# A change to a kernel

A Trainium2 kernel in raw Bass. Each change is traced through the code before it is run; then its result is given, and at the end why.

## The inputs

From the reference program:

~~~python
D_MODEL = 1024
BATCH = 1
SEQ = 256
DEPTH = 1
CHUNK = 64
Q_BLOCK = 128
HEAD_DIM = 64
D_MIX = D_MODEL
SB_HEADS = 8
SB_WIDTH = SB_HEADS * HEAD_DIM
RW_WIDTH = D_MIX - SB_WIDTH
RW_HEADS = RW_WIDTH // HEAD_DIM
DECAY_LORA = 64
AAA_LORA = 64
GATE_LORA = 128
RW_PROJ = 3 * RW_WIDTH + DECAY_LORA + AAA_LORA + GATE_LORA
PROJ_WIDTH = 3 * SB_WIDTH + RW_PROJ
D_FF = 2816
FFN_HALF = 0.5
RMS_EPS = 1e-6
LNX_EPS = 64e-5
GRID_W = 64
CTX_LEN = 256
EPS = 1e-6
N_HEADS = 8
HEAD_DIM_2 = D_MODEL // 16
QK_W = N_HEADS * 2 * HEAD_DIM_2
V_W = N_HEADS * 2 * HEAD_DIM_2
ATTN_SCALE = HEAD_DIM_2 ** -0.5
ROT_FREQS = HEAD_DIM_2 // 4
ROPE_BASE = 10000.0
LAMBDA_STD = 0.1
F_GROUPS = 4
F_GROUP_DIM = D_MODEL // 8
F_W = F_GROUPS * F_GROUP_DIM
Q_OFF = 0
K_OFF = Q_OFF + QK_W
V_OFF = K_OFF + QK_W
F_OFF = V_OFF + V_W
GA_OFF = F_OFF + F_W
GF_OFF = GA_OFF + D_MODEL
PROJ_W = GF_OFF + D_MODEL
N_GROUPS = 4
EXPERTS_PER_GROUP = 4
N_EXPERTS = N_GROUPS * EXPERTS_PER_GROUP
def setup_inputs(seed=0):
    out = dict(first_inputs(seed))
    for name, value in second_inputs(seed + 1).items():
        if name != "x":
            out[name + "_2"] = value
    return out
def setup_inputs(seed=0):
    import zlib
    import numpy as np
    out = dict(_drawn_inputs(seed))
    spreads = {}
    factors = {'sb_q_norm': 3.624,
     'sb_k_norm': 3.914,
     'rw_w2': 5.597,
     'rw_a0': 3.681,
     'rw_k_k': 4.615,
     'rw_k_a': 3.308,
     'rw_ln_w': 3.91,
     'rw_ln_b': 8.0,
     'norm_ffn2': 3.319,
     'b_mod_2': 3.524,
     'norm1_g_2': 8.0,
     'norm2_g_2': 6.545,
     'lam_q1_2': 64.0,
     'lam_k1_2': 64.0,
     'lam_q2_2': 5.192,
     'lam_k2_2': 4.702,
     'subln_g_2': 8.0,
     'b_router_group_2': 8.0,
     'b_router_expert_2': 8.0,
     'final_g_2': 8.106}
    for name, (base, spread) in spreads.items():
        noise = np.random.default_rng([zlib.crc32(name.encode()), seed]).standard_normal(out[name].shape)
        drawn = base * np.exp(spread * noise) if base else spread * noise
        out[name] = __import__('jax').numpy.asarray(drawn.astype(out[name].dtype))
    for name, factor in factors.items():
        out[name] = (out[name] * factor).astype(out[name].dtype)
    return out
~~~

## The kernel

This version passes the check below. Parts that the changes do not touch are left out, as marked.

~~~python
from contextlib import ExitStack
import numpy as np
import concourse.bass as bass
from concourse import mybir
P = 128
F32 = mybir.dt.float32
F32R = mybir.dt.float32r
U32 = mybir.dt.uint32
ACT = mybir.ActivationFunctionType
ALU = mybir.AluOpType
AX_X = mybir.AxisListType.X
T = 256
# ... lines 13 to 17 left out
HD = 64
CH = 64
# ... lines 20 to 39 left out
def constant_table():
# ... lines 41 to 50 left out
    strict = (i[:, None] < i[None, :]) * 1.0
# ... lines 52 to 69 left out
    kn = 2 * np.pi * (np.outer(tok, tok) % T) / T
# ... lines 71 to 116 left out
def build(nc, a, out):
    ctx = ExitStack()
    with ctx:
# ... lines 120 to 140 left out
        for what, count, tags in (("ss", 2, ("n1", "n2", "n3", "ctx", "n4", "n5", "n6")),
                                  ("root", 2, ("n1", "n2", "n3", "ctx", "n4", "n5", "n6")),
                                  ("scaled", 2, ("n1", "n2", "n3", "ctx", "n4", "n5")),
                                  ("turned", 4, ("n1", "n2", "n3", "ctx", "n4", "n5")),
                                  ("cols_a", 4, ("ctx", "n4", "n5")),
                                  ("cols_v", 4, ("ctx", "n4", "n5")),
# ... lines 147 to 151 left out
        for group, events in shared.items():
# ... lines 153 to 156 left out
        def S(name):
            group = base.get(name, (name, 0))[0]
            if group not in sems:
                sems[group] = ctx.enter_context(nc.semaphore(group))
            return sems[group]
        def W(name, n):
            before = base.get(name, (name, 0))[1]
            return S(name), n + before if before else n
        def sb(name, shape):
            return ctx.enter_context(nc.sbuf_tensor(name, shape, F32))
# ... lines 167 to 180 left out
        ps = ctx.enter_context(nc.psum_tensor("ps", [P, 8, 512], F32))
        def C(name):
            at, n = CONSTS[name]
            return cst[:, at:at + n]
        def V(name, i=0):
            at, _ = VEC_AT[name]
            return vec[:, at + i:at + i + 1]
        def A(blk, n=1024, off=0):
            return arena[:, blk * 1024 + off:blk * 1024 + off + n]
# ... lines 190 to 193 left out
        ident, ones, head_mean = C("ident"), C("ones"), C("head_mean")
        def slot(n):
            return ring[:, (n % RING) * SLOT:(n % RING + 1) * SLOT]
        def cols(n):
# ... lines 198 to 280 left out
        kk, sq, kf = tiles(13), tiles(14), tiles(15)
        arz = A(16, 4096).rearrange("p (q k c j n) -> p q k c j n", q=2, k=4, c=NCH, j=2)
        b_bar, k_bar, bonus = tiles(20), tiles(21), tiles(22)
        vz = A(0, 2048).rearrange("p (q t n) -> p q t n", q=2, t=TT)
        b_tok = A(13).rearrange("p (t n) -> p t n", t=TT)
        k_tok = A(10).rearrange("p (t n) -> p t n", t=TT)
        ab_t, rb_t, ak_t, rk_t = (A(j).rearrange("p (i n) -> p i n", n=CH) for j in (6, 7, 8, 9))
# ... lines 288 to 295 stand in the diff
            return ap.rearrange("p (b two n) -> p b two n", two=2, n=2 ** level)[:, :, odd, :]
        def blocks_of_8(ap, level, odd):
            return ap.rearrange("p i (b two n) -> p i b two n", two=2, n=2 ** level)[:, :, :, odd, :]
        level_a = [A(j).rearrange("p (i n) -> p i n", n=CH) for j in (20, 21)]
        rhs_z, u_z = (A(j).rearrange("p (q n) -> p q n", q=2) for j in (20, 21))
# ... lines 301 to 330 left out
        past = CONSTS["causal"][0] + P
# ... lines 332 to 348 left out
        EPS_COL, LNX_COL = C("eps")[:, 0:1], C("eps")[:, 1:2]
        def banks(b0):
            return ps[:, b0:b0 + 2, :].rearrange("p b (f n) -> p (b f) n", f=2)
# ... lines 352 to 361 left out
        def _(sp):
# ... lines 363 to 390 left out
            for i in range(24):
                vec_, part = divmod(i, 4)
# ... lines 393 to 411 left out
            def expert_pair(e0, it, first=False):
                def load_expert(m, src):
# ... lines 414 to 421 left out
                    sp.dma_start(exp_slot(m).rearrange("p (k n) -> p k n", k=src.shape[1]), src).then_inc(
# ... lines 423 to 433 left out
            sp.dma_start(gb[:, 0, :], a["rows"][:, 0:D].broadcast_to([P, D])).then_inc(S("final_gain"), 16)
            with sp.Fori(1, E // 2 - 1) as pair:
                expert_pair(pair * 2, pair)
# ... lines 437 to 445 left out
        def _(pool):
# ... lines 447 to 449 left out
            c0 = VEC_AT["c_2"][0]
            for r in range(2):
                pool.tensor_copy(c_pad[:, :, r], vec[:, c0 + 8 * r:c0 + 8 * r + 8]).then_inc(S("c_padded"), 1)
            pool.wait_ge(*W("w_used", N_FFN1 + 3 * FFC))
            pool.memset(r_scan, 1.0).then_inc(S("reset_ones"), 1)
# ... lines 455 to 465 stand in the diff
                        pool.wait_ge(*W("tt_added", 2 * (level - 2) + t + 1))
                    s8 = slice(8 * t, 8 * t + 8)
                    pool.tensor_tensor(level_a[level % 2][:, s8, :], ab_t[:, s8, :],
                                       C("levels")[:, level * CH:(level + 1) * CH].unsqueeze(1).broadcast_to(
                                           [P, 8, CH]), ALU.mult).then_inc(S("level_a"), 1)
            pool.wait_ge(*W("inv_x", 12))
# ... lines 472 to 474 left out
            for j in range(4):
                gates = mod_rows.rearrange("p (v n) -> p v n", n=256)[32 * j:32 * j + 1, 2:6:3, :]
                pool.tensor_tensor(gates, gates, gate_bias[32 * j:32 * j + 1, :, :], ALU.add).then_inc(
# ... lines 478 to 485 left out
        def _(pe):
# ... lines 487 to 490 left out
            def mm(out_, lhsT, rhs, start=True, stop=True, group=False):
                return pe.matmul(out_, lhsT, rhs, start=start, stop=stop, skip_group_check=group)
# ... lines 493 to 503 left out
            def mm3(out_, w, h, start=True, stop=True, group=False):
                for i, j in ((0, 0), (1, 0), (0, 1)):
                    m = pe.matmul(out_, w[i], h[j], start=start and i + j == 0, stop=stop and j == 1,
                                  skip_group_check=group)
                return m
            def ffn(n0, tag):
                def half(n, bank, it, first=False):
                    split_weight(n, it, 6)
                    for f in range(2):
                        for k in range(KT):
                            if first and f == 0:
                                pe.wait_ge(*W(tag_of_norm[tag] + "_lo", k + 1))
                            m = mm3(ps[:, bank, f * T:(f + 1) * T],
# ... lines 517 to 564 left out
            def mod_part(i):
                vec_, part = divmod(i, 4)
                weight(N_WMOD + i)
                if i == 0:
                    pe.wait_ge(*W("c_padded", 2))
                    pe.wait_ge(*W("gram_k_masked", 8))
                if i == 16:
                    pe.wait_ge(*W("mod_kept", 1))
                w = slot(N_WMOD + i).rearrange("p (k n) -> p k n", k=2)
                at_ = 256 * (vec_ % 2)
                for k in range(2):
                    for j in range(4):
                        m = mm(ps[32 * j:32 * j + 32, 6 + vec_ // 2 % 2, at_:at_ + 256], c_pad[:, 2 * part + k, :],
                               w[:, k, 256 * j:256 * j + 256], start=part == 0 and k == 0,
                               stop=part == 3 and k == 1, group=True)
                m.then_inc(S("w_used"), 1)
            def mod_turned():
# ... lines 582 to 587 left out
                for q, vec_ in enumerate(MOD_VECTORS[2:]):
                    by_four = mod_rows[:, 256 * vec_:256 * (vec_ + 1)].rearrange("p (n k) -> p k n", k=4)
# ... lines 590 to 620 left out
            def four(b0, f, sem):
                for k in range(4):
                    m = f(ps[:, b0 + k // 2, (k % 2) * T:(k % 2 + 1) * T], k)
                    if k % 2:
                        m.then_inc(S(sem), 1)
# ... lines 626 to 640 left out
            four(6, lambda o, k: mm(o, head_mean, sq[:, k, :]), "kk_ms")
# ... lines 642 to 645 left out
            four(4, lambda o, k: mm(o, head_mean, bonus[:, k, :]), "bonus_sum")
# ... lines 647 to 656 left out
            four(4, lambda o, k: mm(o, head_mean, sb_sq_q[:, k, :]), "q_ms")
# ... lines 658 to 667 left out
            four(6, lambda o, k: mm(o, head_mean, sb_sq_k[:, k, :]), "k_ms")
# ... lines 669 to 682 left out
            gram(b_bar, 0, 0, "gram_b")
            gram(b_bar, 1, 2, "gram_b")
            pe.wait_ge(*W("q_ready", 1))
            pe.wait_ge(*W("kn", 1))
            pe.wait_ge(*W("k_tok", 2))
            pe.wait_ge(*W("b_tok", 2))
# ... lines 689 to 749 stand in the diff
                            m = mm(ps[half, bank, h * CH:(h + 1) * CH], w[half, i, :], r[half, i, :])
                        else:
                            m = mm(ps[half, bank, h * CH // 2:(h + 1) * CH // 2], w[half, i, :],
                                   blocks_of(r[half, i, :], level, int(what == "tt")))
                m.then_inc(S("inv_" + what), 1)
            for level in range(6):
                for t in range(TT):
# ... lines 757 to 770 stand in the diff
                    if level < 5:
                        pe.wait_ge(*W("t_added", 2 * level + t))
                        inv(level, t, "t")
                    pe.wait_ge(*W("tt_added", 2 * level + t))
                    inv(level, t, "tt")
            for c in range(NCH):
                t, base = c // 2, (c % 2) * CH
                rows_ = slice(base, base + CH)
# ... lines 779 to 781 left out
                for h in range(8):
                    o = ps[rows_, 0, h * CH:(h + 1) * CH]
                    if c:
                        mm(o, arz[:, h % 2, h // 2, c, 0, :], state[:, c % 2, h // 2, :], stop=False)
                    m = mm(o, ak_t[:, 8 * t + h, :], vz[:, c % 2, t, h * HD:(h + 1) * HD], start=c == 0)
                m.then_inc(S("rec_rhs"), 1)
                mod_part(16 + 2 * c)
                pe.wait_ge(*W("rhs_kept", c + 1))
                for h in range(8):
                    m = mm(ps[rows_, 1, h * CH:(h + 1) * CH], inv_tt[:, 8 * t + h, :],
                           rhs_z[:, c % 2, h * HD:(h + 1) * HD])
                m.then_inc(S("rec_u"), 1)
                mod_part(17 + 2 * c)
# ... lines 795 to 797 left out
                if c < NCH - 1:
                    for h in range(8):
                        o = ps[(h % 2) * HD:(h % 2 + 1) * HD, 4, (h // 2) * HD:(h // 2 + 1) * HD]
                        mm(o, b_tok[:, t, h * HD:(h + 1) * HD], u_z[:, c % 2, h * HD:(h + 1) * HD], stop=False)
                        m = mm(o, k_tok[:, t, h * HD:(h + 1) * HD], vz[:, c % 2, t, h * HD:(h + 1) * HD],
# ... lines 803 to 806 left out
                for h in range(8):
                    o = ps[(h % 2) * HD:(h % 2 + 1) * HD, 2 + c % 2, (h // 2) * CH:(h // 2 + 1) * CH]
                    if c:
                        mm(o, state[:, c % 2, h // 2, :], arz[:, h % 2, h // 2, c, 1, :], stop=False)
                    mm(o, u_z[:, c % 2, h * HD:(h + 1) * HD], rb_t[:, 8 * t + h, :], start=c == 0, stop=False)
                    m = mm(o, vz[:, c % 2, t, h * HD:(h + 1) * HD], rk_t[:, 8 * t + h, :], start=False)
                m.then_inc(S("rec_y"), 1)
            pe.wait_ge(*W("y_kept", 4))
            four(0, lambda o, k: mm(o, head_mean, y_rw[:, k, :]), "y_mean")
# ... lines 816 to 818 left out
            four(2, lambda o, k: mm(o, head_mean, sq[:, k, :]), "y_var")
# ... lines 820 to 872 left out
            def scores(h):
                pe.wait_ge(*W("roped_q", 4))
                pe.wait_ge(*W("roped_k", 4))
                for t in range(TT):
                    if h:
                        pe.wait_ge(*W("att_p", 2 * (2 * (h - 1) + t + 1)))
                    for i in range(2):
                        rows_ = slice(i * HD, (i + 1) * HD)
# ... lines 881 to 1095 left out
        def _(act):
            def f(out_, in_, func, **kw):
                return act.activation(out_, in_, func, **kw)
            def fetch(func):
                f(small[:, 70:71], EPS_COL, func)
            def norm(tag):
                for t in range(TT):
# ... lines 1103 to 1108 left out
                    f(rstd[:, t:t + 1], ssum[:, t:t + 1], ACT.Sqrt, scale=1.0 / D, bias=EPS_COL).then_inc(
                        S(tag + "_root"), 1)
            def norm_cols(tag, gain, shift=None, b0=0, c=1):
                for k in range(4, 8):
                    act.wait_ge(*W(tag + "_turned", k // 2 + 1))
                    f(hall[:, c, k, :], ps[:, b0 + k // 2, (k % 2) * T:(k % 2 + 1) * T], ACT.Identity,
                      scale=gain(k), bias=shift(k) if shift else 0.0).then_inc(S(tag + "_cols_a"), 1)
            def norm_cols_hi(tag, gain):
                for k in range(KT):
                    act.wait_ge(*W(tag + "_turned", k // 2 + 1))
                    f(h_hi[:, k, :], ps[:, 4 + k // 2, (k % 2) * T:(k % 2 + 1) * T], ACT.Copy,
                      scale=gain(k)).then_inc(S(tag + "_hi"), 1)
# ... lines 1121 to 1162 left out
            def high_in(j):
                n = N_WIN + j
                act.wait_ge(*W(f"w_in_slot{n % RING}", 16 * (n // RING + 1)))
                f(win_hi(j), cols(n), ACT.Copy).then_inc(S("win_hi"), 1)
# ... lines 1167 to 1177 left out
            def copy_out(j):
                act.wait_ge(*W("w_used", N_WIN + j + 1))
                bank = ps[:, j % 4, :].rearrange("p (f n) -> p f n", f=2)
# ... lines 1181 to 1192 left out
                f(o, bank, ACT.Copy).then_inc(S("win_copied"), 1)
# ... lines 1194 to 1199 left out
            for k in range(4):
                act.wait_ge(*W("lora_w", k // 2 + 1))
                f(sig_w[:, k, :], ps[:, 4 + k // 2, (k % 2) * T:(k % 2 + 1) * T], ACT.Sigmoid,
                  bias=V("rw_w0", k)).then_inc(S("sig_w"), 1)
            for k in range(4):
                act.wait_ge(*W("lora_a", k // 2 + 1))
                f(av[:, k, :], ps[:, 6 + k // 2, (k % 2) * T:(k % 2 + 1) * T], ACT.Sigmoid,
                  bias=V("rw_a0", k)).then_inc(S("sig_a"), 1)
            copy_out(2)
            act.wait_ge(*W("cum", 1))
            f(w_in_, cum, ACT.Exp, scale=-DECAY).then_inc(S("decays"), 1)
            f(w_inv, cum, ACT.Exp, scale=DECAY).then_inc(S("decays"), 1)
            act.wait_ge(*W("cum", 2))
            f(w_ex, sig_w, ACT.Exp, scale=-DECAY).then_inc(S("decays"), 1)
# ... lines 1214 to 1219 left out
            f(sq, kk, ACT.Square).then_inc(S("kk_sq"), 1)
# ... lines 1221 to 1228 left out
            f(sq, banks(6), ACT.Sqrt, scale=float(HD)).then_inc(S("kk_norm"), 1)
# ... lines 1230 to 1244 left out
            f(sb_sq_q, banks(4), ACT.Sqrt, bias=EPS_COL).then_inc(S("q_root"), 1)
            copy_out(10)
            act.wait_ge(*W("win_copied", 11))
            f(sb_sq_k, kn, ACT.Square).then_inc(S("k_sq"), 1)
# ... lines 1249 to 1253 left out
            f(sb_sq_k, banks(6), ACT.Sqrt, bias=EPS_COL).then_inc(S("k_root"), 1)
            copy_out(12)
            act.wait_ge(*W("arz", 4))
            for t in range(TT):
                act.wait_ge(*W("k_turned", t + 1))
                f(k_tok[:, t, :], ps[:, 6 + t, :], ACT.Copy).then_inc(S("k_tok"), 1)
            bias_at = ROW_AT["b_mod_2"][0]
            gate_rows = a["rows"][:, bias_at:bias_at + 6 * D].rearrange("o (g v n) -> o g v n", g=2, v=3)
# ... lines 1262 to 1305 stand in the diff
                    act.wait_ge(*W("inv_x", i + 1))
                    if level > 1:
                        act.wait_ge(*W("inv_tt", i - 3))
                        act.wait_ge(*W("inv_t", i - 3))
                    f(inv_x[:, 8 * t:8 * t + 8, :], ps[:, t, :].rearrange("p (i n) -> p i n", n=CH),
                      ACT.Copy).then_inc(S("x_kept"), 1)
            keep_mod(1)
            for c in range(NCH):
                rows_ = slice((c % 2) * CH, (c % 2 + 1) * CH)
                act.wait_ge(*W("rec_rhs", c + 1))
                act.wait_ge(*W("u_zero", 1))
                f(rhs_z[rows_, c % 2, :], ps[rows_, 0, :], ACT.Copy).then_inc(S("rhs_kept"), 1)
# ... lines 1318 to 1321 left out
            for j in range(2):
                act.wait_ge(*W("y_centred", j + 1))
                f(sq[:, 2 * j:2 * j + 2, :], y_c[:, 2 * j:2 * j + 2, :], ACT.Square).then_inc(S("y_sq"), 1)
            act.wait_ge(*W("y_var", 2))
            f(y_n, banks(2), ACT.Sqrt, bias=LNX_COL).then_inc(S("y_root"), 1)
# ... lines 1327 to 1337 left out
            norm_cols_hi("n3", lambda k: V("norm_ffn2", k))
            for t in range(TT):
# ... lines 1340 to 1342 left out
                f(small[:, 24 + t:25 + t], small[:, 22 + t:23 + t], ACT.Sqrt, scale=1.0 / D,
                  bias=EPS_COL).then_inc(S("ctx_root"), 1)
            def mod(j, k):
                return modc[:, 8 * j + k:8 * j + k + 1]
            def ctx_columns():
                act.wait_ge(*W("mod_cols", 3))
                act.wait_ge(*W("ctx_turned", 4))
                for k in range(4, 8):
                    f(ctx_h[:, k, :], ps[:, 4 + k // 2, (k % 2) * T:(k % 2 + 1) * T], ACT.Identity,
                      scale=mod(5, k), bias=mod(4, k)).then_inc(S("ctx_cols_a"), 1)
# ... lines 1353 to 1372 left out
            def keep_product(j):
# ... lines 1374 to 1383 left out
                elif j < 12:
                    f(v_all[:, :, (j - 8) * 256:(j - 7) * 256], banks(b0), ACT.Copy).then_inc(S("w2_copied"), 1)
# ... lines 1386 to 1392 left out
            def attend(h):
                for t in range(TT):
# ... lines 1395 to 1398 left out
                    for i in range(2):
                        f(probs[n % 4][:, i, :], ps[:, 4 + 2 * t + i, :], ACT.Exp, scale=HD ** -0.5,
                          bias=small[:, 28 + 2 * t + i:29 + 2 * t + i],
# ... lines 1402 to 1413 left out
            f(small[:, 32:34], ps[:, 1, 0:2], ACT.Exp).then_inc(S("lam_exp"), 1)
# ... lines 1415 to 1437 left out
            f(heads_rms, heads_ss, ACT.Sqrt, scale=1.0 / P, bias=EPS_COL).then_inc(S("heads_root"), 1)
# ... lines 1439 to 1443 left out
            def heads_high(j):
                act.wait_ge(*W("heads_turned", j + 1))
                f(heads_hi[:, 2 * j:2 * j + 2, :], halves(4 + j), ACT.Copy, scale=small[:, 44:45]).then_inc(
# ... lines 1447 to 1475 left out
            for t in range(TT):
# ... lines 1477 to 1479 left out
                f(rstd[:, t:t + 1], ssum[:, t:t + 1], ACT.Sqrt, scale=1.0 / D, bias=EPS_COL).then_inc(
# ... lines 1481 to 1488 left out
            for t in range(TT):
                act.wait_ge(*W("n5_inv", t + 1))
                f(xn[:, t, :].rearrange("q (c k p) -> q c k p", c=2, k=4),
                  x[:, t, :].rearrange("q (c p k) -> q c k p", c=2, k=4), ACT.Copy,
                  scale=rstd[:, t:t + 1]).then_inc(S("n5_scaled"), 1)
            fetch(ACT.Exp)
            act.wait_ge(*W("route_max", 1))
            f(rt(7, 8), rt(6, 8), ACT.Exp).then_inc(S("route_exp"), 1)
            act.wait_ge(*W("route_diff", 1))
            f(rt(9, 2), rt(24, 2), ACT.Exp).then_inc(S("route_exp"), 1)
            act.wait_ge(*W("rounds", 1))
            n_r = act.value_load(n_rounds[0:1, 0:1].bitcast(U32), min_val=1, max_val=4)
            def select():
                for k in range(4, 8):
                    f(h_sel[:, k, :], ps[:, 3, (k - 4) * P:(k - 3) * P], ACT.Identity, scale=mod(3, k),
                      bias=mod(2, k)).then_inc(S("h_sel_a"), 1)
# ... lines 1505 to 1515 left out
            for h in range(2):
                for t in range(TT):
# ... lines 1518 to 1522 left out
                    if h == 0:
                        f(half_mean[:, t:t + 1], halves_ss[:, t:t + 1], ACT.Identity, scale=1.0 / D,
                          bias=EPS_COL).then_inc(S("n6_mean"), 1)
                    else:
                        act.wait_ge(*W("n6_mean", t + 1))
                        f(rstd[:, t:t + 1], halves_ss[:, 2 + t:3 + t], ACT.Sqrt, scale=1.0 / D,
                          bias=half_mean[:, t:t + 1]).then_inc(S("n6_root"), 1)
        @block.vector
        def _(v):
            steps = [0]
            def link(ins):
                steps[0] += 1
                ins.then_inc(S("v_step"), 1)
                v.wait_ge(*W("v_step", steps[0]))
            stt, ts, tt = v.scalar_tensor_tensor, v.tensor_scalar, v.tensor_tensor
# ... lines 1538 to 1564 left out
            def add_rows(tag, used, scale):
                tile_0_of = {"x1_done": 1, "x2_done": 2, "x3_done": 3}
                for t in range(TT):
                    v.wait_ge(*(W("w_used", used) if t else W("tile_0", tile_0_of[tag])))
                    for h in range(2):
                        s = slice(h * 512, (h + 1) * 512)
                        stt(x[:, t, s], ps[:, 4 + 2 * t + h, :], scale, x[:, t, s], ALU.mult, ALU.add).then_inc(
# ... lines 1572 to 1603 left out
            ts(mu_rest, vec[:, VEC_AT["rw_mu"][0]:VEC_AT["rw_mu"][0] + 14], -1.0, 1.0, ALU.mult, ALU.add).then_inc(
# ... lines 1605 to 1609 left out
            def mod_columns():
                for q, r, j, gain in ((0, 0, 0, None), (0, 1, 4, None), (1, 0, 1, "norm1_g_2"),
# ... lines 1612 to 1626 left out
                    if gain:
                        g0 = VEC_AT[gain][0]
                        link(m)
                        stt(c_, c_, 1.0, vec[:, g0:g0 + 8], ALU.add, ALU.mult).then_inc(S("mod_cols"), 1)
# ... lines 1631 to 1640 left out
            ts(small[:, 20:21], V("sb_q_norm"), 0.125, None, ALU.mult).then_inc(S("q_gain"), 1)
# ... lines 1642 to 1655 left out
            v.tensor_tensor_scan(cum.rearrange("p k n -> p (k n)"), r_scan, sig_w.rearrange("p k n -> p (k n)"),
                                 0.0, ALU.mult, ALU.add).then_inc(S("cum"), 1)
# ... lines 1658 to 1662 left out
            for k in range(4):
                ts(kk[:, k, :], xk[:, k, :], V("rw_k_k", k), None, ALU.mult).then_inc(S("kk_raw"), 1)
# ... lines 1665 to 1674 left out
            for k in range(4):
                m = stt(bonus[:, k, :], xr[:, k, :], V("rw_r_k", k), kf[:, k, :], ALU.mult, ALU.mult)
            m.then_inc(S("bonus_prod"), 1)
            v.wait_ge(*W("kk_norm", 1))
            link(ts(sq, sq, 1e-12, None, ALU.max))
            link(v.reciprocal(sq, sq))
            stt(kk, kk, 1.0, sq, ALU.mult, ALU.mult).then_inc(S("kk_unit"), 1)
# ... lines 1682 to 1691 left out
            for j, src, scale, w in ((0, kk, "neg_half", w_ex), (1, xr, "half", w_in_)):
                for q in range(2):
                    stt(arz[:, q, :, :, j, :].rearrange("p k c n -> p (k c) n"), chunks(src),
                        C(scale)[:, q:q + 1], chunks(w), ALU.mult, ALU.mult).then_inc(S("arz"), 1)
# ... lines 1696 to 1700 left out
            stt(bonus, banks(4), float(HD), xv, ALU.mult, ALU.mult).then_inc(S("bonus_v"), 1)
# ... lines 1702 to 1705 left out
            stt(q_sb, q_raw, small[:, 20:21], sb_sq_q, ALU.mult, ALU.mult).then_inc(S("q_ready"), 1)
            v.wait_ge(*W("arz", 4))
            for t in range(TT):
                v.wait_ge(*W("v_turned", t + 1))
                for q in range(2):
                    ts(vz[:, q, t, :], ps[:, 6 + t, :], C("half")[:, q:q + 1], None, ALU.mult).then_inc(
# ... lines 1712 to 1714 left out
            stt(kn, kn, V("sb_k_norm"), sb_sq_k, ALU.mult, ALU.mult).then_inc(S("kn"), 1)
            v.wait_ge(*W("w_end", 1))
            for sem, ab, rb, b0 in (("gram_b", ab_t, rb_t, 0), ("gram_k", ak_t, rk_t, 4)):
                for j in range(4):
                    v.wait_ge(*W(sem, j + 1))
                    src = ps[:, b0 + j, :].rearrange("p (i w n) -> p i w n", w=2, n=CH)
# ... lines 1721 to 1748 stand in the diff
                v.wait_ge(*W("inv_x", t + 1))
                tt(inv_t[:, s8, :], inv_t[:, s8, :], ps[:, t, :].rearrange("p (i n) -> p i n", n=CH),
                   ALU.add).then_inc(S("t_added"), 1)
                tt(inv_tt[:, s8, :], inv_tt[:, s8, :], level_a[0][:, s8, :], ALU.add).then_inc(S("tt_added"), 1)
            for level in range(1, 6):
                for t in range(TT):
                    i = 2 * level + t
                    s8 = slice(8 * t, 8 * t + 8)
# ... lines 1757 to 1767 stand in the diff
            for c in range(NCH):
                rows_ = slice((c % 2) * CH, (c % 2 + 1) * CH)
                v.wait_ge(*W("rec_u", c + 1))
                v.wait_ge(*W("u_zero", 1))
                v.tensor_copy(u_z[rows_, c % 2, :], ps[rows_, 1, :]).then_inc(S("u_kept"), 1)
                if c < NCH - 1:
                    v.wait_ge(*W("rec_state", c + 1))
                    sums = ps[:, 4, 0:256].rearrange("p (k n) -> p k n", k=4)
                    if c:
                        v.wait_ge(*W("rec_y", c))
                        link(tt(state_sum, sums, state[:, c % 2, :, :], ALU.add))
                        sums = state_sum
                    tt(state[:, (c + 1) % 2, :, :], sums, w_end[:, :, c].unsqueeze(2).broadcast_to([P, 4, HD]),
# ... lines 1781 to 1785 left out
            for k in range(4):
                m = ts(bonus[:, k, :], bonus[:, k, :], V("rw_ln_b", k), None, ALU.add)
# ... lines 1788 to 1791 left out
            for k in range(4):
                m = stt(y_c[:, k, :], y_c[:, k, :], V("rw_ln_w", k), g_rw[:, k, :], ALU.mult, ALU.mult)
# ... lines 1794 to 1797 left out
            tt(mix[1], y_n, bonus, ALU.add).then_inc(S("rw_out"), 1)
# ... lines 1799 to 1805 left out
            norm_cols_lo("n3", lambda k: V("norm_ffn2", k))
# ... lines 1807 to 1813 left out
            def ctx_columns():
                v.wait_ge(*W("mod_cols", 3))
                v.wait_ge(*W("ctx_turned", 4))
                for k in range(4):
                    ts(ctx_h[:, k, :], ps[:, 4 + k // 2, (k % 2) * T:(k % 2 + 1) * T], mod(5, k), mod(4, k), ALU.mult,
                       ALU.add).then_inc(S("ctx_cols_v"), 1)
# ... lines 1820 to 1832 left out
            ts(small[:, 44:45], V("subln_g_2"), 1.0 - LAM_INIT, None, ALU.mult).then_inc(S("head_gain"), 1)
            swap = list(range(16, 32)) + list(range(16))
            wide = lambda name: C(name).unsqueeze(1).broadcast_to([P, 2, T])
            for j in range(8):
# ... lines 1837 to 1844 left out
                if j < 4:
                    tt(k_all[:, 2 * j:2 * j + 2, T:2 * T], rope_raw[g], rope_sh[g], ALU.add).then_inc(
# ... lines 1847 to 1849 left out
                else:
                    tt(q_all[:, 2 * (j - 4):2 * (j - 4) + 2, :], rope_raw[g], rope_sh[g], ALU.add).then_inc(
# ... lines 1852 to 1856 left out
            def row_max(n):
# ... lines 1858 to 1861 left out
                ts(small[:, 28 + 2 * t:30 + 2 * t], mx, -HD ** -0.5, None, ALU.mult).then_inc(S("att_max"), 1)
            def combine(n):
# ... lines 1864 to 1873 left out
                stt(o, probs[n % 4][:, 1, :], s_[:, 1:2], o, ALU.mult, ALU.add).then_inc(S("att_a"), 1)
# ... lines 1875 to 1896 left out
            by_head = heads_rms.rearrange("p (t h) -> p t h", t=TT)
            for j in range(4):
                pair = heads[:, :, 2 * j:2 * j + 2, :]
# ... lines 1900 to 1912 left out
            for c in range(2):
                v.wait_ge(*W("w_used", N_FO + c + 1))
                tt(y_mix[:, 4 * c:4 * c + 4, :], gf[:, 4 * c:4 * c + 4, :], banks(2 * c), ALU.mult).then_inc(
# ... lines 1916 to 1918 left out
            for c in range(4):
# ... lines 1920 to 1924 left out
                tt(y_mix[:, s2, :], y_mix[:, s2, :], ga[:, s2, :], ALU.add).then_inc(S("y_mix"), 1)
# ... lines 1926 to 1936 left out
            tt(shift_sum[0:1, :], shift_sum[0:1, :], row_f[:, 1024:1044], ALU.add).then_inc(S("route_shift"), 1)
            for t in range(TT):
                v.wait_ge(*(W("w_used", N_O2 + 4) if t else W("tile_0", 4)))
                for h in range(2):
                    s = slice(h * 512, (h + 1) * 512)
                    link(tt(gated[:, t, s], ps[:, 2 * t + h, :], gb[:, 0, s], ALU.mult))
                    tt(x[:, t, s], x[:, t, s], gated[:, t, s], ALU.add).then_inc(S("x4_done"), 1)
# ... lines 1944 to 2016 left out
            tt(rt(4), rt(13), rt(16), ALU.add).then_inc(S("chosen"), 1)
            v.tensor_reduce(r1(24), g8(8), AX_X, ALU.add).then_inc(S("route_diff"), 1)
# ... lines 2019 to 2024 left out
            tt(tab(pos_tab, 0), turned(rt(20)), turned(rt(21)), ALU.add).then_inc(S("tables"), 1)
# ... lines 2026 to 2039 left out
            def select():
                for k in range(4):
                    ts(h_sel[:, k, :], ps[:, 2, k * P:(k + 1) * P], mod(3, k), mod(2, k), ALU.mult,
                       ALU.add).then_inc(S("h_sel_v"), 1)
# ... lines 2044 to 2054 left out
            for r in range(1, 4):
                ts(tab(pos_tab, r), tab(pos_tab, 0), -float(SLOTS * r), None, ALU.add).then_inc(S("tables"), 1)
            ts(pos_tab[:, 128:136], C("iota")[:, 0:8], 0.0, None, ALU.mult).then_inc(S("tables"), 1)
# ... lines 2058 to 2071 left out
            ts(gate_tab[:, 128:136], C("iota")[:, 0:8], 0.0, None, ALU.mult).then_inc(S("tables"), 1)
# ... lines 2073 to 2111 left out
~~~

## The check

Each version is built for the chip and then run in the instruction-level simulator with its race detector on. The run must end, and the outputs must be finite and agree with the reference within bounds. A version can fail by a data race, a semaphore race, a deadlock, NaN or inf, wrong values, a read of memory that it has not written, or a refusal by the build. The simulator fills memory that was never written with NaN and refuses most reads of bytes that still belong to an earlier tile.

## Change 1, to the kernel above

~~~diff
--- before.py
+++ after.py
@@ -288,8 +288,10 @@
         q_raw, kn = tiles(23), tiles(24)
         v_sb = A(25).rearrange("p (t n) -> p t n", t=TT)
         q_sb = tiles(4)
-        sb_e, sb_sp, sb_att = ([A(j, 768).rearrange("p (h n) -> p h n", h=2) for j in js]
-                               for js in ((23, 20), (11, 21), (15, 3)))
+        sb_a = A(2, 2048).rearrange("p (g h q n) -> p g h q n", g=2, h=2, q=2)
+        sb_b = A(5).rearrange("p (h k n) -> p h k n", h=2, k=4)
+        z_a = ps[:, 2:6, :].rearrange("p (g h) (q n) -> p g h q n", g=2, q=2)
+        z_b = ps[:, 0:2, :].rearrange("p h (k n) -> p h k n", k=4)
         mix = [tiles(26), tiles(2)]
         inv_t, inv_tt, inv_x = (A(j).rearrange("p (i n) -> p i n", n=CH) for j in (23, 11, 15))
         def blocks_of(ap, level, odd):
@@ -455,11 +457,11 @@
             pool.wait_ge(*W("reset_ones", 1))
             pool.memset(r_scan.rearrange("p (c n) -> p c n", n=CH)[:, :, 0:1], 0.0).then_inc(S("reset_mask"), 1)
             pool.wait_ge(*W("gram_b_masked", 8))
-            pool.wait_ge(*W("sb_sum", 4))
             for m in (inv_t, inv_tt):
                 pool.tensor_copy(m, C("eye_st").unsqueeze(1).broadcast_to([P, 16, CH])).then_inc(S("inv_init"), 1)
-            pool.wait_ge(*W("sb_expo", 4))
             for level in range(6):
+                if level == 1:
+                    pool.wait_ge(*W("gram_k", 4))
                 for t in range(TT):
                     if level >= 2:
                         pool.wait_ge(*W("inv_x", 2 * (level - 2) + t + 1))
@@ -689,61 +691,56 @@
             gram(k_bar, 0, 4, "gram_k")
             gram(k_bar, 1, 6, "gram_k")
             def sb_scores(p):
-                g = p % 2
-                if p < 2:
-                    pe.wait_ge(*W("gram_b_masked", 4 * (p + 1)))
-                else:
-                    pe.wait_ge(*W("sb_expo", p - 1))
+                g, q = divmod(p, 2)
+                if q == 0:
+                    pe.wait_ge(*(W("gram_k_masked", 4) if g else W("gram_b_masked", 8)))
                 for h in range(2):
                     rows_ = slice(h * HD, (h + 1) * HD)
-                    mm(ps[:, 2 * g + h, 0:256], kn[rows_, p, 0:P], q_sb[rows_, p, :], group=True)
+                    mm(z_a[:, g, h, q, :], kn[rows_, p, 0:P], q_sb[rows_, p, :], start=q == 0, group=True)
                 for h in range(2):
                     rows_ = slice(h * HD, (h + 1) * HD)
-                    m = mm(ps[:, 2 * g + h, 256:384], kn[rows_, p, P:T], q_sb[rows_, p, P:T], start=False,
-                           group=True)
+                    m = mm(z_b[:, h, p, :], kn[rows_, p, P:T], q_sb[rows_, p, P:T], start=p == 0, group=True)
                 m.then_inc(S("sb_z"), 1)
-            def sb_sums(p):
-                g = p % 2
-                pe.wait_ge(*W("sb_sp", p + 1))
-                for h in range(2):
-                    sp_ = sb_sp[g][:, h, :]
-                    mm(ps[:, 2 * g + h, 0:256], C("neg_tri"), sp_[:, 0:256], start=False, group=True)
-                    mm(ps[:, 2 * g + h, 128:256], C("neg_ones"), sp_[:, 256:384], start=False, group=True)
-                    m = mm(ps[:, 2 * g + h, 256:384], C("neg_tri"), sp_[:, 256:384], start=False, group=True)
-                m.then_inc(S("sb_sum"), 1)
-            def sb_values(p):
-                g = p % 2
-                pe.wait_ge(*W("sb_att", p + 1))
-                if p == 0:
-                    pe.wait_ge(*W("gram_k_masked", 4))
-                for h in range(2):
-                    o = ps[h * HD:(h + 1) * HD, 4 + p // 2, (p % 2) * T:(p % 2 + 1) * T]
-                    v_ = v_sb[:, :, (2 * p + h) * HD:(2 * p + h + 1) * HD]
-                    mm(o, v_[:, 0, :], sb_att[g][:, h, 0:256], group=True)
-                    m = mm(o[:, P:T], v_[:, 1, :], sb_att[g][:, h, 256:384], start=False, group=True)
+            def sb_sums_a(g):
+                for q in range(2):
+                    pe.wait_ge(*W("sb_sp", 3 * g + q + 1))
+                    for h in range(2):
+                        mm(z_a[:, g, h, q, :], C("neg_tri"), sb_a[:, g, h, q, :], start=False, group=True)
+            def sb_sums_b(g):
+                pe.wait_ge(*W("sb_sp", 3 * g + 3))
+                for q in range(2):
+                    for h in range(2):
+                        sp_ = sb_b[:, h, 2 * g + q, :]
+                        mm(z_a[:, g, h, q, P:T], C("neg_ones"), sp_, start=False, group=True)
+                        m = mm(z_b[:, h, 2 * g + q, :], C("neg_tri"), sp_, start=False, group=True)
+                    m.then_inc(S("sb_sum"), 1)
+            def sb_values(g):
+                for q in range(2):
+                    p = 2 * g + q
+                    pe.wait_ge(*W("sb_att", 3 * g + 3))
+                    for h in range(2):
+                        o = ps[h * HD:(h + 1) * HD, 2 + g, q * T:(q + 1) * T]
+                        v_ = v_sb[:, :, (2 * p + h) * HD:(2 * p + h + 1) * HD]
+                        mm(o, v_[:, 0, :], sb_a[:, g, h, q, :], group=True)
+                        m = mm(o[:, P:T], v_[:, 1, :], sb_b[:, h, p, :], start=False, group=True)
                 m.then_inc(S("sb_o"), 1)
-            sb_scores(0)
-            sb_scores(1)
+            for p in range(4):
+                sb_scores(p)
             for i in range(6):
                 mod_part(i)
-            for p in range(4):
-                sb_sums(p)
-                mod_part((6, 7, 10, 11)[p])
-                if p >= 1:
-                    sb_values(p - 1)
-                if p + 2 < 4:
-                    sb_scores(p + 2)
-                if p == 1:
-                    mod_part(8)
-                    mod_part(9)
-            sb_values(3)
-            pe.wait_ge(*W("sbo_sq", 2))
-            four(2, lambda o, k: mm(o, head_mean, sq[:, k, :]), "sbo_ms")
+            sb_sums_a(0)
+            mod_part(6)
+            sb_sums_b(0)
+            mod_part(7)
+            sb_sums_a(1)
+            sb_sums_b(1)
+            sb_values(0)
+            sb_values(1)
             def inv(level, t, what):
                 for h in range(8):
                     i = 8 * t + h
-                    w, r, bank = {"x": (level_a[level % 2], inv_t, t), "t": (inv_tt, inv_x, 2),
-                                  "tt": (inv_x, inv_tt, 3)}[what]
+                    w, r, bank = {"x": (level_a[level % 2], inv_t, t), "t": (inv_tt, inv_x, 4),
+                                  "tt": (inv_x, inv_tt, 5)}[what]
                     for q in range(2):
                         half = slice(q * CH, (q + 1) * CH)
                         if what == "x":
@@ -757,14 +754,19 @@
                     pe.wait_ge(*W("level_a", 2 * level + t + 1))
                     if level == 0:
                         pe.wait_ge(*W("inv_init", 2))
-                        pe.wait_ge(*W("sb_expo", 4))
+                        pe.wait_ge(*W("sb_expo", 6))
                     else:
                         pe.wait_ge(*W("t_added", 2 * level + t - 1))
                     inv(level, t, "x")
                 if level == 0:
+                    pe.wait_ge(*W("sbo_sq", 2))
+                    four(4, lambda o, k: mm(o, head_mean, sq[:, k, :]), "sbo_ms")
+                    mod_part(8)
+                    mod_part(9)
                     pe.wait_ge(*W("sbo_root", 1))
-                if level >= 2:
-                    mod_part(10 + level)
+                else:
+                    for i in ((10,), (11,), (12,), (13,), (14, 15))[level - 1]:
+                        mod_part(i)
                 for t in range(TT if level else 0):
                     pe.wait_ge(*W("x_kept", 2 * level + t - 1))
                     pe.wait_ge(*W("tt_added", 2 * level + t - 1))
@@ -1262,44 +1264,46 @@
             for j in range(4):
                 act.dma_start(gate_bias[32 * j:32 * j + 1, :, :],
                               gate_rows[:, :, 2, 256 * j:256 * (j + 1)]).then_inc(S("gate_bias"), 16)
-            def sb_exp(p):
-                g = p % 2
-                z = ps[:, 2 * g:2 * g + 2, 0:384]
-                act.wait_ge(*W("sb_z", p + 1))
-                if p == 0:
-                    act.wait_ge(*W("gram_k", 4))
-                if p >= 2:
-                    act.wait_ge(*W("sb_sp", p - 1))
-                f(sb_e[g], z, ACT.Abs).then_inc(S("sb_abs"), 1)
-                act.wait_ge(*W("sb_abs", p + 1))
-                f(sb_e[g], sb_e[g], ACT.Exp, scale=-1.0).then_inc(S("sb_exp"), 1)
-            def sb_log(p):
-                g = p % 2
-                act.wait_ge(*W("sb_exp", p + 1))
-                f(sb_e[g], sb_e[g], ACT.Ln, bias=1.0).then_inc(S("sb_ln"), 1)
-            def sb_weights(p):
-                g = p % 2
-                act.wait_ge(*W("sb_expo", p + 1))
-                f(sb_att[g], sb_att[g], ACT.Exp).then_inc(S("sb_att"), 1)
+            def sb_exp(g):
+                act.wait_ge(*(W("sb_size", 2) if g else W("sb_abs", 1)))
+                f(sb_a[:, g], sb_a[:, g], ACT.Exp, scale=-1.0).then_inc(S("sb_exp"), 1)
+                act.wait_ge(*W("sb_size", 2 * g + 1))
+                pair = sb_b[:, :, 2 * g:2 * g + 2, :]
+                f(pair, pair, ACT.Exp, scale=-1.0).then_inc(S("sb_exp"), 1)
+            def sb_log(g):
+                act.wait_ge(*W("sb_exp", 2 * g + 1))
+                for q in range(2):
+                    one = sb_a[:, g, :, q, :]
+                    f(one, one, ACT.Ln, bias=1.0).then_inc(S("sb_ln"), 1)
+                act.wait_ge(*W("sb_exp", 2 * g + 2))
+                pair = sb_b[:, :, 2 * g:2 * g + 2, :]
+                f(pair, pair, ACT.Ln, bias=1.0).then_inc(S("sb_ln"), 1)
+            def sb_weights(g):
+                for q in range(2):
+                    act.wait_ge(*W("sb_expo", 3 * g + q + 1))
+                    one = sb_a[:, g, :, q, :]
+                    f(one, one, ACT.Exp).then_inc(S("sb_att"), 1)
+                act.wait_ge(*W("sb_expo", 3 * g + 3))
+                pair = sb_b[:, :, 2 * g:2 * g + 2, :]
+                f(pair, pair, ACT.Exp).then_inc(S("sb_att"), 1)
             def keep_mod(b):
                 act.wait_ge(*W("w_used", N_WMOD + 8 * (b + 1)))
                 f(mod_rows[:, 512 * b:512 * (b + 1)], ps[:, 6 + b % 2, :], ACT.Copy).then_inc(S("mod_kept"), 1)
-            for p in range(4):
-                if p >= 2:
-                    sb_weights(p - 2)
-                sb_exp(p)
-                if p % 2:
-                    sb_log(p - 1)
-                    sb_log(p)
-            sb_weights(2)
-            sb_weights(3)
+            act.wait_ge(*W("sb_z", 2))
+            f(sb_a[:, 0], z_a[:, 0], ACT.Abs).then_inc(S("sb_abs"), 1)
+            sb_exp(0)
+            sb_exp(1)
+            sb_log(0)
+            sb_log(1)
+            sb_weights(0)
+            sb_weights(1)
             for j in range(2):
-                act.wait_ge(*W("sb_o", 2 * j + 2))
-                f(sq[:, 2 * j:2 * j + 2, :], ps[:, 4 + j, :].rearrange("p (f n) -> p f n", f=2),
+                act.wait_ge(*W("sb_o", j + 1))
+                f(sq[:, 2 * j:2 * j + 2, :], ps[:, 2 + j, :].rearrange("p (f n) -> p f n", f=2),
                   ACT.Square).then_inc(S("sbo_sq"), 1)
             keep_mod(0)
             act.wait_ge(*W("sbo_ms", 2))
-            f(kn, banks(2), ACT.Sqrt, bias=EPS_COL).then_inc(S("sbo_root"), 1)
+            f(kn, banks(4), ACT.Sqrt, bias=EPS_COL).then_inc(S("sbo_root"), 1)
             for level in range(1, 6):
                 for t in range(TT):
                     i = 2 * level + t
@@ -1721,28 +1725,43 @@
                     for w, o, mask in ((0, ab, "strict"), (1, rb, "incl")):
                         tt(o[:, 4 * j:4 * j + 4, :], src[:, :, w, :],
                            C(mask).unsqueeze(1).broadcast_to([P, 4, CH]), ALU.mult).then_inc(S(sem + "_masked"), 1)
-            both = lambda name: C(name).unsqueeze(1).broadcast_to([P, 2, 384])
-            def sb_softplus(p):
-                g = p % 2
-                v.wait_ge(*W("sb_ln", p + 1))
-                link(stt(sb_sp[g], ps[:, 2 * g:2 * g + 2, 0:384], 0.0, sb_e[g], ALU.max, ALU.add))
-                tt(sb_sp[g], sb_sp[g], both("causal"), ALU.mult).then_inc(S("sb_sp"), 1)
-            def sb_exponent(p):
-                g = p % 2
-                v.wait_ge(*W("sb_sum", p + 1))
-                if p >= 2:
-                    v.wait_ge(*W("sb_o", p - 1))
-                stt(sb_att[g], ps[:, 2 * g:2 * g + 2, 0:384], 0.0, both("causal_add"), ALU.min,
-                    ALU.add).then_inc(S("sb_expo"), 1)
-            for p in (0, 2):
-                sb_softplus(p)
-                sb_softplus(p + 1)
-                sb_exponent(p)
-                sb_exponent(p + 1)
+            strict, add = C("causal")[:, 0:P], C("causal_add")
+            twice = lambda m: m.unsqueeze(1).broadcast_to([P, 2, m.shape[1]])
+            by_four = lambda m: m.unsqueeze(1).unsqueeze(1).broadcast_to([P, 2, 2, P])
+            def sb_size(z, o):
+                link(v.tensor_copy(o, z))
+                stt(o, z, -1.0, o, ALU.mult, ALU.max).then_inc(S("sb_size"), 1)
+            def sb_softplus(g):
+                for q in range(2):
+                    v.wait_ge(*W("sb_ln", 3 * g + q + 1))
+                    one = sb_a[:, g, :, q, :]
+                    link(stt(one, z_a[:, g, :, q, :], 0.0, one, ALU.max, ALU.add))
+                    tt(one[:, :, 0:P], one[:, :, 0:P], twice(strict), ALU.mult).then_inc(S("sb_sp"), 1)
+                v.wait_ge(*W("sb_ln", 3 * g + 3))
+                pair = sb_b[:, :, 2 * g:2 * g + 2, :]
+                link(stt(pair, z_b[:, :, 2 * g:2 * g + 2, :], 0.0, pair, ALU.max, ALU.add))
+                tt(pair, pair, by_four(strict), ALU.mult).then_inc(S("sb_sp"), 1)
+            def sb_exponent(g):
+                for q in range(2):
+                    v.wait_ge(*W("sb_sum", 2 * g + q + 1))
+                    stt(sb_a[:, g, :, q, :], z_a[:, g, :, q, :], 0.0, twice(add[:, 0:T]), ALU.min,
+                        ALU.add).then_inc(S("sb_expo"), 1)
+                for p in range(2 * g, 2 * g + 2):
+                    m = stt(sb_b[:, :, p, :], z_b[:, :, p, :], 0.0, twice(add[:, T:T + P]), ALU.min, ALU.add)
+                m.then_inc(S("sb_expo"), 1)
+            v.wait_ge(*W("sb_z", 2))
+            sb_size(z_b[:, :, 0:2, :], sb_b[:, :, 0:2, :])
+            v.wait_ge(*W("sb_z", 4))
+            sb_size(z_a[:, 1], sb_a[:, 1])
+            sb_size(z_b[:, :, 2:4, :], sb_b[:, :, 2:4, :])
+            sb_softplus(0)
+            sb_softplus(1)
+            sb_exponent(0)
+            sb_exponent(1)
             def sb_out(k):
                 v.wait_ge(*W("sbo_root", 1))
                 link(v.reciprocal(kn[:, k, :], kn[:, k, :]))
-                stt(mix[0][:, k, :], banks(4)[:, k, :], V("sb_out_norm", k), kn[:, k, :], ALU.mult,
+                stt(mix[0][:, k, :], banks(2)[:, k, :], V("sb_out_norm", k), kn[:, k, :], ALU.mult,
                     ALU.mult).then_inc(S("sb_out"), 1)
             for t in range(TT):
                 s8 = slice(8 * t, 8 * t + 8)
@@ -1757,11 +1776,11 @@
                     if level < 5:
                         v.wait_ge(*W("inv_t", i - 1))
                         cols = blocks_of_8(inv_t[:, s8, :], level, 0)
-                        tt(cols, cols, ps[:, 2, 0:256].rearrange("p (i b n) -> p i b n", i=8, n=2 ** level),
+                        tt(cols, cols, ps[:, 4, 0:256].rearrange("p (i b n) -> p i b n", i=8, n=2 ** level),
                            ALU.add).then_inc(S("t_added"), 1)
                     v.wait_ge(*W("inv_tt", i - 1))
                     cols = blocks_of_8(inv_tt[:, s8, :], level, 1)
-                    tt(cols, cols, ps[:, 3, 0:256].rearrange("p (i b n) -> p i b n", i=8, n=2 ** level),
+                    tt(cols, cols, ps[:, 5, 0:256].rearrange("p (i b n) -> p i b n", i=8, n=2 ** level),
                        ALU.add).then_inc(S("tt_added"), 1)
                 if level < 5:
                     sb_out(level - 1)
~~~

### Trace

1. Hunks.
- 288: `sb_e/sb_sp/sb_att` become `sb_a` (arena blocks 2-3) and `sb_b` (block 5); `z_a` is PSUM banks 2-5 (bank 2+2g+h, q picks 256 columns), `z_b` banks 0-1 (bank h, p picks 128 columns).
- 455: Pool drops `sb_sum` 4 and `sb_expo` 4, adds `gram_k` 4 at level 1.
- 689: PE issues four `sb_scores`, then sums and values per g; values go to banks 2-3; `inv` t/tt move to banks 4, 5.
- 757: level 0 waits `sb_expo` 6; `sbo_ms` moves to banks 4-5; `mod_part` 8-15 are re-placed.
- 1262: ACT reworked per g; one `Abs` on `z_a[:, 0]` after `sb_z` 2.
- 1721: DVE gains `sb_size`; softplus and exponent per g; `sb_out` reads `banks(2)`.
- 1757: DVE reads banks 4, 5.

2. Semaphore totals. `sb_z` 4; `sb_abs` 1; `sb_size` 3 (waits 1, 2, 3); `sb_exp` 4 (waits 1-4); `sb_ln` 6, `sb_sp` 6, `sb_expo` 6, `sb_att` 6 (waits 3g+1..3g+3); `sb_sum` 4; `sb_o` 2. Each has one incrementing engine and every wait is reachable.

3. Is there a cycle? DVE masks gram_b (8), gram_k (8), then `sb_size`. PE `sb_scores(2)` waits `gram_k_masked` 4 and `mod_part(0)` waits 8; both come before DVE's `sb_z` waits. ACT `sb_exp(1)` needs `sb_size` 3, which needs only `sb_z` 4. `sb_sums_a(0)` needs `sb_sp` 1, 2, from `sb_ln` 1, 2, all upstream. DVE `sb_softplus(1)` needs only `sb_ln` 4-6. The chain unwinds.

4. PE score writes against earlier readers. p=0 waits `gram_b_masked` 8, freeing banks 0-3. p=2 writes banks 4, 5 after `gram_k_masked` 4, which is j=0, 1 of gram_k, banks 4 and 5. Closed by those waits.

5. `z_b` banks 0-1, trip by trip. PE writes `z_b[:, h, p, :]` for p=0..3: bank 0 and bank 1, columns 0-127, 128-255, 256-383, 384-511, all 128 partitions. DVE runs:
`v.wait_ge(*W("sb_z", 2))`
`sb_size(z_b[:, :, 0:2, :], sb_b[:, :, 0:2, :])`
This reads banks 0 and 1, columns 0-255, twice (copy, then `stt`). After raising `sb_z` to 2, PE enters `sb_scores(2)`. Its only wait is `gram_k_masked` 4, and `sb_scores(3)` has none. Both write banks 0 and 1, columns 256-511.
Does anything order those writes against the DVE reads? DVE has issued all eight gram_k masks before reaching the `sb_z` 2 wait, so `gram_k_masked` 4 says nothing about `sb_size`. PE first hears of `sb_size` through `sb_sp` 1 in `sb_sums_a(0)`, after p=3. DVE hears of p=2, 3 only at `sb_z` 4, placed after this `sb_size`. The accesses are unordered in both directions. The Trainium skill's page "PSUM — Partial Sum Buffer" states that a TensorE write and a VectorE read in one bank and quadrant collide even at disjoint columns, raising an error and corrupting reads. The bytes are disjoint but the banks and quadrants are shared: a PSUM bank conflict. The old layout gave each p its own bank pair (2g, 2g+1).

6. ACT `Abs` on `z_a[:, 0]`, banks 2-3, after `sb_z` 2. PE p=2, 3 write banks 4, 5, 0, 1, and `mod_part` 0-5 write bank 6. The next write to banks 2-3 is `sb_sums_a(0)`, behind `sb_sp`, `sb_ln`, `sb_abs`. DVE reads banks 2-3 only after `sb_ln` 1. This access is ordered. Its destination, block 2, overlaps `A(0, 2048)`? No: `vz` is blocks 0-1. Earlier users of blocks 2, 3 and 5 stand in lines left out.

7. Sums against softplus, same question. `sb_sums_a(0)`, q=0, waits `sb_sp` 1 and writes banks 2, 3 columns 0-255. DVE's q=1 trip meanwhile reads `z_a[:, 0, :, 1, :]`, banks 2, 3 columns 256-511, gated only by `sb_ln` 2. Nothing orders these: a second conflict of the same kind. `sb_sums_b(0)` waits `sb_sp` 3 and writes banks 0-1 columns 0-255, while `sb_softplus(1)` reads banks 0-1 columns 256-511 before raising `sb_sp` 6: a third. `sb_exponent(0)` q=0 reads banks 2-3 after `sb_sum` 1 while the q=1 matmuls of `sb_sums_b(0)` still write them: a fourth. `sb_exponent(0)` also reads banks 0-1 against `sb_sums_b(1)`.

8. Written-bits. Banks 2+2g+h start with `start=q == 0`; q=1 lands on cleared bits and overwrites. Banks 0-1 start at p=0 only; p=1..3 overwrite fresh columns. Sums accumulate on set bits. `mod_part` starts touch banks 6-7 only. In `sb_values`, q=1's start clears the bank on head h's quadrants after q=0's group has finished, leaving the data. Accumulation is right.

9. `sb_values`. g=0 writes bank 2 after `sb_att` 3, which follows `sb_expo` 3 and so all DVE reads of banks 2-3 by `sb_exponent(0)`. g=1 writes bank 3 after `sb_att` 6. ACT squares bank 2 after `sb_o` 1 while PE writes bank 3, a different bank. `sq` (block 14) is read by `sbo_ms` after `sbo_sq` 2.

10. Removed Pool waits. `inv_t` (block 23) and `inv_tt` (block 11) no longer alias attention buffers. Block 23 is `q_raw`, read before `q_ready`; the Pool's `gram_b_masked` 8 comes later on DVE. `level_a[0]` (block 20, `b_bar`) is written after `gram_b_masked` 8, so after the gram_b matmuls. `level_a[1]` (block 21, `k_bar`) has the new `gram_k` 4. Other readers of those blocks are in lines left out.

11. Inversion. Level 0 "x" writes banks 0-1 after `sb_expo` 6. `sbo_ms` writes banks 4-5 after the same wait. `inv` t/tt write banks 4-5 after `sbo_root` 1. `sb_out` reads banks 2-3 at levels 1-4, while ACT's squares finished before `sbo_root`; `mix[1]` in block 2 is written much later. `mod_part(8)`, `vec_` 2, goes to bank 7, apart from `keep_mod(0)` on bank 6. `keep_mod(0)` needs `w_used` of parts 0-7, issued earlier. Parts 10-15 still precede the recurrence.

12. Operands. `sb_size` uses one PSUM tensor input per instruction, with `link` between copy and `stt`. max(-z, z) equals the former `Abs`. Its `stt` takes four-dimensional views, `[P,2,2,128]` and `[P,2,2,256]`; whether the builder accepts that rank for `scalar_tensor_tensor` the Trainium skill does not say. The mask on `one[:, :, 0:P]` covers the diagonal block only, which matches a causal table whose columns 128-255 are ones; the table is left out.

13. Weighing. Counts close, no cycle appears, and accumulation flags hold. The printed lines leave PE writes and DVE reads of one bank unordered on every schedule: first banks 0-1 in step 5 (`sb_scores(2)`, `(3)` against `sb_size` after `sb_z` 2), then the cases of step 7. The bytes are disjoint in each, so a detector that tracks bytes alone would let them through and the version could pass; a refusal over operand rank is a lesser possibility. The forecast is a data race, a PSUM bank conflict on banks 0-1.

Verdict before the run: it fails with a data race (chance of passing: 17 in 100).

### Result

The version failed with a data race.

~~~text
PsumBankConflict: PSUM bank conflict (core 0): DVE READ(ps) and the earlier PE WRITE(ps) both use PSUM bank 0, partitions 0-31, and nothing orders them: the earlier instruction is PE instruction #2107 and engine DVE is only synchronized with PE instructions through #2100.
Prior Instruction I-2412 :  PE Matmult out=[dt.float32@ps_set+384:[[4096, 128], [1, 128]]] in=[dt.float32@arena_set+4992:[[27648, 64], [1, 128]], dt.float32@arena_set+25472:[[27648, 64], [1, 128]]] start_tensor_calc=False stop_tensor_calc=True tile_size=(64, 128) tile_position=(0, 0) 
Current Instruction I-8224 : DVE TensorCopy wait:S[sb_z]>=2 out=[dt.float32@arena_set+5120:[[27648, 128], [512, 2], [1, 256]]] in=[dt.float32@ps_set:[[4096, 128], [512, 2], [1, 256]]]  update:S[v_step]++1
~~~

## Trying a fix

Step 5 found this: PE #2107 is `sb_scores(3)`, h=0, writing `ps` column 384 in bank 0, while `sb_z` 2 synchronizes DVE only through #2100. The repair must order whole banks, including every pair in step 7, so the waits move to each bank's last writer or reader.

~~~diff
--- before.py
+++ after.py
@@ -703,10 +703,10 @@
                 m.then_inc(S("sb_z"), 1)
             def sb_sums_a(g):
+                pe.wait_ge(*W("sb_sp", 3 * g + 2))
                 for q in range(2):
-                    pe.wait_ge(*W("sb_sp", 3 * g + q + 1))
                     for h in range(2):
                         mm(z_a[:, g, h, q, :], C("neg_tri"), sb_a[:, g, h, q, :], start=False, group=True)
             def sb_sums_b(g):
-                pe.wait_ge(*W("sb_sp", 3 * g + 3))
+                pe.wait_ge(*W("sb_sp", 6))
                 for q in range(2):
                     for h in range(2):
@@ -1743,14 +1743,14 @@
                 tt(pair, pair, by_four(strict), ALU.mult).then_inc(S("sb_sp"), 1)
             def sb_exponent(g):
+                v.wait_ge(*W("sb_sum", 2 * g + 2))
                 for q in range(2):
-                    v.wait_ge(*W("sb_sum", 2 * g + q + 1))
                     stt(sb_a[:, g, :, q, :], z_a[:, g, :, q, :], 0.0, twice(add[:, 0:T]), ALU.min,
                         ALU.add).then_inc(S("sb_expo"), 1)
+                v.wait_ge(*W("sb_sum", 4))
                 for p in range(2 * g, 2 * g + 2):
                     m = stt(sb_b[:, :, p, :], z_b[:, :, p, :], 0.0, twice(add[:, T:T + P]), ALU.min, ALU.add)
                 m.then_inc(S("sb_expo"), 1)
-            v.wait_ge(*W("sb_z", 2))
+            v.wait_ge(*W("sb_z", 4))
             sb_size(z_b[:, :, 0:2, :], sb_b[:, :, 0:2, :])
-            v.wait_ge(*W("sb_z", 4))
             sb_size(z_a[:, 1], sb_a[:, 1])
             sb_size(z_b[:, :, 2:4, :], sb_b[:, :, 2:4, :])
~~~

All scores now precede `sb_size`. Both softplus trips precede the sums on their `z_a` banks, all six precede sums on banks 0-1, and `sb_sum` 4 precedes exponent reads there. No cycle follows: `sb_sp` 6 needs only `sb_z` and ACT steps, and `sb_sum` 4 needs no exponent. The remaining risk is reuse of arena blocks 2, 3, 5 and 11, or a semaphore group, in left-out lines; passing remains likelier. Chance of passing: 80 in 100.

The patched version passed the check.

The pass confirms that the patch, as one piece, satisfies the bank rule; no hunk was tested alone, and the patched version was not run on a chip. It cures the fault and keeps the packed layout. It gives up the overlap of DVE's first `sb_size` with later scores and the overlaps of step 7, such as `sb_sums_b(0)` with `sb_softplus(1)`. The forecast's "only `sb_z` and ACT steps" is false: `sb_sp` 6 also needs `sb_size` 3.

## Why change 1 failed

The deciding rule is in the message and in the Trainium skill, "PSUM — Partial Sum Buffer": two engines must be ordered per bank and quadrant, even at disjoint columns. On a chip an overlap in time raises the collision error and corrupts reads (not run).

In the original kernel p and p+2 shared banks 2g, 2g+1, and `sb_scores` waited `sb_expo` p-1 before rewriting them.

The trace in hindsight. Step 5 decided it, though its "gave each p its own bank pair" is false: `g = p % 2`, so p and p+2 shared a pair. Step 2's "waits 3g+1..3g+3" is false for `sb_att`, which is waited only at 3g+3, that is 3 and 6.

The result settles two doubts: the detector checks banks, not only bytes (step 13), and the build accepted the operand views (step 12). Step 7's conflicts were never reported; the patched version orders them as well. Steps 6, 10 and 12 rested in part on left-out lines.

To carry over. When a change packs the outputs of several loop trips into one PSUM bank, check, for each reader on another engine, that every matmul into that bank and quadrant, not only those of the columns it reads, is covered by the reader's wait or itself waits for the reader.
